# A change to a kernel

A Trainium2 kernel in Tile. Each change is traced through the code before it is run; then its result is given, and at the end why.

## The inputs

From the reference program:

~~~python
D_MODEL = 2048
BATCH = 1
SEQ = 512
DEPTH = 1
DEC_BATCH = 8
DEC_SEQ = 1
PAST_LEN = 2048
PAGE_SIZE = 128
N_META = 16
HEAD_DIM = 64
N_Q_HEADS = 16
N_KV_HEADS = 4
Q_PER_KV = N_Q_HEADS // N_KV_HEADS
ATTN_WIDTH = N_Q_HEADS * HEAD_DIM
KV_WIDTH = N_KV_HEADS * HEAD_DIM
WINDOW = 128
BLOCK = 128
ROPE_THETA = 10000.0
SSM_WIDTH = D_MODEL // 2
SSM_GROUP = 16
N_SSM_GROUPS = SSM_WIDTH // SSM_GROUP
SSM_STATE = 64
EPS = 1e-6
Q_END = ATTN_WIDTH
K_END = Q_END + KV_WIDTH
V_END = K_END + KV_WIDTH
ZA_END = V_END + ATTN_WIDTH
U_END = ZA_END + SSM_WIDTH
ZS_END = U_END + SSM_WIDTH
GA_END = ZS_END + D_MODEL
IN_WIDTH = GA_END + D_MODEL
IN_SPLITS = (Q_END, K_END, V_END, ZA_END, U_END, ZS_END, GA_END)
kernel_name = "hybrid_swa_sink_s5_meta_decode_step"
~~~

The reference program's inputs, by name, type and shape:

~~~text
x_prompt: float32 [1, 512, 2048]
x_sample: float32 [8, 1, 2048]
cache_win_k: float32 [1, 8, 128, 4, 64]
cache_win_v: float32 [1, 8, 128, 4, 64]
cache_meta_k: float32 [1, 8, 16, 4, 64]
cache_meta_v: float32 [1, 8, 16, 4, 64]
state_ssm_re: float32 [1, 8, 64, 64]
state_ssm_im: float32 [1, 8, 64, 64]
meta_tokens: float32 [16, 2048]
norm_gain: float32 [1, 2048]
w_in: float32 [1, 2048, 8704]
q_norm_gain: float32 [1, 64]
k_norm_gain: float32 [1, 64]
sinks: float32 [1, 16]
a_re: float32 [1, 64, 64]
a_im: float32 [1, 64, 64]
log_dt: float32 [1, 64]
b_re: float32 [1, 64, 64, 16]
b_im: float32 [1, 64, 64, 16]
c_re: float32 [1, 64, 16, 64]
c_im: float32 [1, 64, 16, 64]
d_skip: float32 [1, 1024]
w_glu: float32 [1, 1024, 1024]
b_glu: float32 [1, 1024]
w_attn_out: float32 [1, 1024, 2048]
w_ssm_out: float32 [1, 1024, 2048]
w_out: float32 [1, 2048, 2048]
~~~

## The kernel

This version passes the check below. Parts that the changes do not touch are left out, as marked.

~~~python
import math
from contextlib import ExitStack
import numpy as np
import concourse.bass as bass
import concourse.tile as tile
from concourse import mybir
F32 = mybir.dt.float32
F32R = mybir.dt.float32r
I32 = mybir.dt.int32
AF = mybir.ActivationFunctionType
ALU = mybir.AluOpType
AX = mybir.AxisListType
P = 128
L = 66
NB = 2
NC = 132
CH = 268
def bc(ap, axis, n):
    a = ap.unsqueeze(axis)
    s = list(a.shape)
    s[axis] = n
    return a.to_broadcast(s)
class Mostly:
    def __init__(self, a, b):
        self.a, self.b = a, b
    def __getattr__(self, name):
        return getattr(self.a if name in ("tensor_tensor", "tensor_scalar", "tensor_copy", "memset") else self.b, name)
def acc_exp(v, pool, out, x, n):
    c = pool.tile([P, n], F32, name="ex_c")
    k = pool.tile([P, n], F32, name="ex_k")
    r = pool.tile([P, n], F32, name="ex_r")
    q = pool.tile([P, n], F32, name="ex_q")
    ki = pool.tile([P, n], I32, name="ex_i")
# ... lines 34 to 46 left out
def cmul(v, pool, out, a, br, bi, sh, tag):
    n = int(np.prod(sh))
    pat = {1: "p (r a) -> p r a", 2: "p (r a b) -> p r a b"}[len(sh)]
    kw = dict(zip("ab", sh))
    t1 = pool.tile([P, 2 * n], F32, name=tag + "1").rearrange(pat, r=2, **kw)
    t2 = pool.tile([P, 2 * n], F32, name=tag + "2").rearrange(pat, r=2, **kw)
    v.tensor_tensor(out=t1, in0=a, in1=bc(br, 1, 2), op=ALU.mult)
    v.tensor_tensor(out=t2, in0=a, in1=bc(bi, 1, 2), op=ALU.mult)
    v.tensor_tensor(out=out[:, 0], in0=t1[:, 0], in1=t2[:, 1], op=ALU.subtract)
    v.tensor_tensor(out=out[:, 1], in0=t1[:, 1], in1=t2[:, 0], op=ALU.add)
KEPT = (("prm", (3, 32)), ("lam", (2, 32)), ("lamp", (2, 4, 32)), ("Fk", (8, 32)), ("nF", (2, 32)), ("r4", (32,)),
        ("T6", (2, 32, 6)), ("T11", (2, 32, 11)), ("car", (2, 32)))
NKEPT = sum(int(np.prod(s)) for _, s in KEPT)
def shaped(ap, sh):
    n = "abc"[:len(sh)]
    return ap if len(sh) == 1 else ap.rearrange(f"p ({' '.join(n)}) -> p {' '.join(n)}", **dict(zip(n, sh)))
class Places:
    def __init__(self, flats, spots):
        self.free, self.spots, self.at = [[f, 0] for f in flats], dict(spots), {}
    def take(self, n):
        for f in self.free:
            if f[1] + n <= f[0].shape[1]:
                f[1] += n
                return f[0][:, f[1] - n:f[1]]
        raise ValueError("no place")
    def tile(self, shape, dt, name=None):
        n = int(np.prod(shape[1:]))
        if name not in self.at:
            spot = self.spots.get(name)
            if spot:
                base, o = spot
                if base not in self.at:
                    self.at[base] = self.take(self.spots[base, "size"])
                self.at[name] = self.at[base][:, o:]
            else:
                self.at[name] = self.take(n)
        t = self.at[name][:, 0:n]
        return shaped(t if dt == F32 else t.bitcast(dt), shape[1:])
# ... lines 85 to 98 left out
def kept(ap):
    r, o = {}, 0
    for nm, sh in KEPT:
        n = int(np.prod(sh))
        r[nm] = shaped(ap[:, o:o + n], sh)
        o += n
    r["Fre"], r["nFre"], r["nFim"] = r["Fk"][:, 0], r["nF"][:, 0], r["nF"][:, 1]
    return r
def ssm_prep(nc, K, tmp, psum, dram, R, ident, a_prm, later):
# ... lines 108 to 110 left out
    are, aim, ldt = prm[:, 0], prm[:, 1], prm[:, 2]
    dt = tmp.tile([P, 32], F32, name="dt")
    acc_exp(v, tmp, dt, ldt, 32)
    yield 3.0
    x = tmp.tile([P, 32], F32, name="xr")
    v.tensor_tensor(out=x, in0=are, in1=dt, op=ALU.mult)
    rho = tmp.tile([P, 32], F32, name="rho")
    acc_exp(v, tmp, rho, x, 32)
    th = tmp.tile([P, 32], F32, name="th")
# ... lines 120 to 122 left out
    n = tmp.tile([P, 2, 32], F32, name="sc_n")
    k = tmp.tile([P, 2, 32], F32, name="sc_k")
    r = tmp.tile([P, 2, 32], F32, name="sc_r")
    s = tmp.tile([P, 2, 32], F32, name="sc_s")
    q = tmp.tile([P, 2, 32], F32, name="sc_q")
# ... lines 128 to 149 left out
    e1 = tmp.tile([P, 2, 32], F32, name="e1")
# ... lines 151 to 154 left out
    g = tmp.tile([P, 2, 32], F32, name="f_g")
    m2 = tmp.tile([P, 32], F32, name="f_m")
    t = tmp.tile([P, 32], F32, name="f_t")
# ... lines 158 to 163 left out
    naim = tmp.tile([P, 32], F32, name="f_n")
    v.tensor_scalar(out=naim, in0=aim, scalar1=-1.0, scalar2=None, op0=ALU.mult)
    Fq = tmp.tile([P, 2, 32], F32, name="f_q")
# ... lines 167 to 180 left out
    ft = psum.tile([P, 512], F32, name="tr")
    fts = tmp.tile([P, 2, P], F32, name="fts")
# ... lines 183 to 189 left out
    FD = dram.tile([8, 32, P], F32, name="FD")
# ... lines 191 to 197 left out
    def norm(z, sh, tag):
        nn = int(np.prod(sh))
        a = tmp.tile([P, 2 * nn], F32, name=tag + "a").rearrange("p (r a) -> p r a", r=2)
        zz = z.rearrange("p r a b -> p r (a b)") if len(sh) == 2 else z
        v.tensor_tensor(out=a, in0=zz, in1=zz, op=ALU.mult)
        v.tensor_tensor(out=a[:, 0], in0=a[:, 0], in1=a[:, 1], op=ALU.add)
        v.tensor_scalar(out=a[:, 0], in0=a[:, 0], scalar1=-0.5, scalar2=1.5, op0=ALU.mult, op1=ALU.add)
        v.tensor_tensor(out=zz, in0=zz, in1=bc(a[:, 0], 1, 2), op=ALU.mult)
    def powers(tab, z, cnt, tag):
# ... lines 207 to 209 left out
        for i in range(3):
            nz = tmp.tile([P, 2, 32], F32, name=f"{tag}z{i}")
# ... lines 212 to 226 left out
    for n in ("z2", "z4"):
        nz = tmp.tile([P, 2, 32], F32, name=n)
# ... lines 229 to 231 left out
    Z = tmp.tile([P, 2, 32], F32, name="Z")
    cmul(v, tmp, Z, zs[2], zs[1][:, 0], zs[1][:, 1], (32,), "c32_")
    Zs = yield from powers(T11, Z, 11, "zb")
    c = tmp.tile([P, 2, 32], F32, name="zc")
    c2 = tmp.tile([P, 2, 32], F32, name="zc2")
# ... lines 237 to 242 left out
def ssm_states(nc, cst, pool, R, a_h0):
    v = nc.vector
    A0, N0 = (cst.tile([P, 32, 2, 8], F32, name=n) for n in ("A0", "N0"))
    nc.sync.dma_start(out=A0, in_=a_h0)
    R["A0"], R["N0"] = A0, N0
    R["sst"] = cst.tile([P, 32, 2, 8], F32, name="sst")
    R["pst"] = cst.tile([P, 32, 2], F32, name="pst")
# ... lines 250 to 253 left out
    t1, t2 = (pool.tile([P, 2, 512], F32, name=n, bufs=1)[:, 0].rearrange("p (a r s) -> p a r s", a=32, r=2) for n in ("rt1", "rt2"))
# ... lines 255 to 260 left out
def ssm_consts(nc, pool, dram, R, D, ub, a_bT, a_bN, a_cT, e32, d_skip, later, free):
    v = nc.vector
    ps = slice(4 * ub, 4 * ub + 4)
    f4 = pool.tile([P, 2, 512], F32, name="f4", bufs=1)
# ... lines 265 to 267 left out
    bN = pool.tile([P, 4, 2, 32], F32, name="bN", bufs=1)
    nc.sync.dma_start(out=bN, in_=a_bN[:, ps])
    c = pool.tile([P, 4, 2, 32], F32, name="c", bufs=1)
# ... lines 271 to 273 left out
    t1 = pool.tile([P, 4, 2, 4, 32], F32, name="ct1", bufs=1)
    t2 = pool.tile([P, 4, 2, 4, 32], F32, name="ct2", bufs=1)
    s1 = pool.tile([P, 4, 2, 32], F32, name="s1", bufs=1)
    s2 = pool.tile([P, 4, 2, 32], F32, name="s2", bufs=1)
    bb = pool.tile([P, 4, 2, 32], F32, name="bb", bufs=1)
    def times(dst, src, x):
        nc.scalar.activation(out=dst, in_=src, func=AF.Copy, scale=x)
# ... lines 281 to 296 left out
    B = pool.tile([P, 2, 512], F32, name="B")
    nc.sync.dma_start(out=B, in_=a_bT[ub])
    CL = pool.tile([P, 4, 2, 5, 32], F32, name="CL")
# ... lines 300 to 302 left out
    r1 = pool.tile([P, 2, 512], F32, name="rt1", bufs=1)
    r2 = pool.tile([P, 2, 512], F32, name="rt2", bufs=1)
# ... lines 305 to 326 left out
    k0 = pool.tile([P, P], F32, name="k0", bufs=1)
    nc.scalar.copy(out=k0[:, 32:P], in_=kp[:, 32:P])
    v.scalar_tensor_tensor(out=k0[:, 0:32], in0=e32, scalar=d_skip[:, ub:ub + 1], in1=kp[:, 0:32], op0=ALU.mult, op1=ALU.add)
    kD = dram.tile([P, P], F32, name="kD4", bufs=2)
# ... lines 331 to 334 left out
    tab = pool.tile([P, 2, 4, L], F32, name="tab")
    x = R["T11"][:, :, ps]
    y = R["T6"][:, :, ps]
    t1 = pool.tile([P, 4, 11, 6], F32, name="rt1", bufs=1)
    t2 = pool.tile([P, 4, 11, 6], F32, name="rt2", bufs=1)
    tv = tab.rearrange("p r a (i j) -> p r a i j", j=6)
    def outer(dst, i, j):
        v.tensor_tensor(out=dst, in0=bc(x[:, i], 3, 6), in1=bc(y[:, j], 2, 11), op=ALU.mult)
# ... lines 343 to 357 left out
def ssm_load(nc, U, uD):
    src = uD.rearrange("(a q) c -> q a c", a=4)
    for r in range(4):
        s, c = divmod(r, 2)
        rows, o = U[32 * r:32 * r + 32], c * CH
        nc.gpsimd.dma_start(out=rows[:, :, 12:8 + NC], in_=src[:, :, o + 8 + 128 * s:o + 136 + 128 * s])
        nc.gpsimd.dma_start(out=rows[:, :, 8:12], in_=src[:, :, o + 4 * s:o + 4 * s + 4])
    for rows, k in ((U[0:32], 0), (U[96:128], 8 + NC)):
        for c in range(2):
            nc.gpsimd.dma_start(out=rows[:, :, k + 4 * c:k + 4 * c + 4], in_=src[:, :, c * CH + 264:c * CH + CH])
def ssm_block(nc, pool, R, D, ub, y_out, later):
    v = nc.vector
    U, T = R["U"][ub % 2], R["T"][ub % 2]
    w = pool.tile([P, NB, 4, 2, L], F32, name="w", bufs=1)
    H = R["H"]
# ... lines 373 to 377 left out
    def place(h, i, e):
        if (h, i) == (1, 0):
            return bu[2][:, 140 * e:140 * e + 140]
        return bu[e][:, 280:420] if h else bu[i][:, 140 * e:140 * e + 140]
# ... lines 382 to 389 left out
    for h in range(2):
        p1 = pool.tile([P, 2, 2, NB, L], F32, name="p1", tag="rt1", bufs=1)
        p2 = pool.tile([P, 2, 2, NB, L], F32, name="p2", tag="rt2", bufs=1)
# ... lines 393 to 408 left out
    for n in range(NB):
        if n:
            g = w[:, n - 1, :, :, L - 1]
            k1 = pool.tile([P, 4, 2], F32, name="k1", bufs=1)
            k2 = pool.tile([P, 4, 2], F32, name="k2", bufs=1)
# ... lines 414 to 422 left out
    for n in range(NB):
        t1 = pool.tile([P, 4, 2, L], F32, name="rt1", bufs=1)
        t2 = pool.tile([P, 4, 2, L], F32, name="rt2", bufs=1)
# ... lines 426 to 445 left out
    ga = pool.tile([P, 4, 140], F32, name="g", bufs=1)
# ... lines 447 to 464 left out
NEG = -1.0e30
def rsqrt_dve(nc, pool, out, v_, shape, tag, end="t", iters=3):
    v = nc.vector
    t = pool.tile(shape, F32, name=tag + end)
    oi, vi = out.bitcast(I32), v_.bitcast(I32)
    v.tensor_scalar(out=oi, in0=vi, scalar1=1, scalar2=None, op0=ALU.arith_shift_right)
    v.tensor_scalar(out=oi, in0=oi, scalar1=-1.0, scalar2=1597463007.0, op0=ALU.mult, op1=ALU.add)
    for _ in range(iters):
        v.tensor_tensor(out=t, in0=v_, in1=out, op=ALU.mult)
        v.scalar_tensor_tensor(out=t, in0=t, scalar=-0.5, in1=out, op0=ALU.mult, op1=ALU.mult)
        v.scalar_tensor_tensor(out=out, in0=t, scalar=1.5, in1=out, op0=ALU.add, op1=ALU.mult)
def sample_heads(nc, pool, dram, smc, idn, raw, rk, rq, ps, later):
    v = nc.vector
    x, sw, rb = (pool.tile([P, 12, 8], F32, name=n, bufs=1) for n in ("x12", "s12", "r12"))
    qs, kvs = (pool.tile([P, n, 8], F32, name=nm, bufs=1) for nm, n in (("qs", 8), ("kvs", 4)))
# ... lines 480 to 508 left out
    qt = pool.tile([64, P], F32, name="qt", bufs=1)
    kt = pool.tile([32, P], F32, name="kt", bufs=1)
    nc.scalar.copy(out=qt, in_=ps[0:64, 0:128])
    nc.scalar.copy(out=kt, in_=ps[0:32, 128:256])
    qD = dram.tile([8, 8, P], F32, name="qD")
    kD = dram.tile([2, 8, 2, P], F32, name="kD")
# ... lines 515 to 520 left out
class Attn:
    def __init__(self, nc, pool, psum, dram, C, oT, gates, raw, rk, rq, later):
        self.nc, self.pool, self.psum, self.dram, self.C, self.oT = nc, pool, psum, dram, C, oT
        self.KH = [pool.tile([P, 4, 144], F32R, name=f"KH{i}", bufs=1) for i in range(4)]
        self.KL = [pool.tile([P, 4, 144], F32R, name=f"KL{i}", bufs=1) for i in range(4)]
        self.VV = pool.tile([P, 4, 256], F32, name="V", bufs=1)
        self.V = [self.VV[:, i] for i in range(4)]
        self.Vm = pool.tile([P, 256], F32, name="Vm", bufs=1)
        self.pm = pool.tile([P, 4, P], F32, name="pm", bufs=1)
        for t in (self.Vm, self.pm):
            nc.gpsimd.memset(t[64:128], 0.0)
        self.raw, self.rk, self.rq, self.gates = raw, rk, rq, gates
        self.QT, self.D = {}, {}
        self.held, self.later = None, later
    def load(self, i, W, row):
        nc, pool = self.nc, self.pool
        cs = slice(CH - W, CH)
        sb = pool.tile([P, 2, W], F32, name="sb")
        nc.sync.dma_start(out=sb, in_=self.raw[i][:, :, cs])
        sw = pool.tile([P, 2, W], F32, name="sw")
# ... lines 541 to 543 left out
        rb = pool.tile([P, 2 * W], F32, name="rb")
# ... lines 545 to 547 left out
    def load_q(self, kv):
        self.pre = [self.load(4 + n, 260, lambda h: self.rq[2 * n + h]) for n in (2 * kv, 2 * kv + 1)]
# ... lines 550 to 568 left out
    def keys(self, k_out):
# ... lines 570 to 572 left out
        for e in range(2):
            sb = yield from self.rope(rows[e], CH, self.C["kg"], self.C["kgs"])
            nc.sync.dma_start(out=k_out[e], in_=sb)
            for h in range(2):
                kv, own = 2 * e + h, slice(64 * h, 64 * h + 64)
                M = bc(sb[own, :, 0:8], 1, 4)
                def tm(t, part):
                    a = t[part]
                    b = a[:, :, 16:144].rearrange("p b (c s i) -> p c b s i", c=2, s=2)
                    return (b[:, 0], b[:, 1], a[:, :, 0:16].rearrange("p b (c i) -> p b c i", c=2))
                T = [sb[own, c, 8:264].rearrange("p (s b i) -> p b s i", s=2, b=4) for c in range(2)]
                KH, KL = self.KH[kv], self.KL[kv]
# ... lines 585 to 592 left out
    def values(self, e):
        nc, pool = self.nc, self.pool
        sb = pool.tile([P, 2, CH], F32, name="sv")
        nc.sync.dma_start(out=sb, in_=self.raw[2 + e])
        yield None
        vb = pool.tile([P, 4, P], F32, name="vb", tag=("po", "pp")[e], bufs=1)
# ... lines 599 to 601 left out
        mt = pool.tile([P, 4, 2, 8], F32, name="mt", bufs=1)
# ... lines 603 to 605 left out
        with self.later():
            ps, pm = (self.psum.tile([P, 512], F32, name=n) for n in ("tr", "wg"))
# ... lines 608 to 614 left out
    def queries(self, kv):
        nc, v = self.nc, self.nc.vector
        for j in range(2):
            sb = yield from self.rope(self.pre[j], 260, self.C["qg"], self.C["qgs"], True)
            for h in range(2):
                q = self.pool.tile([P, 4, P], F32R, name=f"QT{2 * j + h}", bufs=1)
# ... lines 621 to 627 left out
    def scores(self, kv, b):
        nc, pool, v, C = self.nc, self.pool, self.nc.vector, self.C
        KH = self.KH[kv].rearrange("p b k -> p (b k)")
        KL = self.KL[kv].rearrange("p b k -> p (b k)")
        k0 = 144 * (b - 1) + 16 if b else 0
        S = pool.tile([P, 4, 145], F32, name="S")
        nc.gpsimd.tensor_copy(out=S[:, :, 144], in_=C["sink"][:, 4 * kv:4 * kv + 4])
        for j in range(2):
            ps = self.psum.tile([P, 2, 512], F32, name="aux")
# ... lines 637 to 646 left out
    def softmax(self, kv, S):
        nc, pool, v, C = self.nc, self.pool, self.nc.vector, self.C
        m = pool.tile([P, 4], F32, name="m")
        v.tensor_reduce(out=m, in_=S, axis=AX.X, op=ALU.max)
        v.tensor_scalar(out=m, in0=m, scalar1=-0.125, scalar2=None, op0=ALU.mult)
        den = pool.tile([P, 4], F32, name="den")
# ... lines 653 to 656 left out
        Pn = pool.tile([P, 4, P], F32, name="Pn", bufs=1)
        Pm = pool.tile([P, 4, 16], F32, name="Pm", bufs=1)
# ... lines 659 to 662 left out
    def turn(self, kv, b, Pn, Pm):
        nc, pool, v, C = self.nc, self.pool, self.nc.vector, self.C
        ps, pv = (self.psum.tile([P, 512], F32, name=n) for n in ("tr", "wg"))
# ... lines 666 to 668 left out
        po = pool.tile([P, 4, P], F32, name="po", bufs=1)
# ... lines 670 to 674 left out
        if b:
            pp = pool.tile([P, 4, P], F32, name="pp", bufs=1)
# ... lines 677 to 679 left out
    def weigh(self, kv, b, pv, parts):
        nc = self.nc
        for i, (V, pr) in enumerate(parts):
            for e in range(2):
                nc.tensor.matmul(pv[64 * e:64 * e + 64, 0:256], lhsT=V, rhs=pr[:, e::2],
                                 start=(i == 0), stop=(i == len(parts) - 1))
        for x in range(2):
            o, g = (t[:, :, 0:256].rearrange("p c (s b i) -> p b c s i", s=2, b=4)[:, b]
                    for t in (self.oT[:, 2 * kv + x], self.zr[:, x]))
            nc.vector.tensor_tensor(out=o, in0=pv[:, 128 * x:128 * x + 128].rearrange("p (c s i) -> p c s i", c=2, s=2),
                                    in1=g, op=ALU.mult)
    def gate(self, kv):
        self.zr = self.pool.tile([P, 2, 2, 260], F32, name="zr", bufs=1)
        self.nc.sync.dma_start(out=self.zr.rearrange("p x c w -> p x (c w)"),
                               in_=self.gates[2 * kv:2 * kv + 2].rearrange("x p w -> p x w"))
    def blocks(self, kv, last):
        for b in range(4):
# ... lines 697 to 699 left out
            with self.later():
                S = self.scores(kv, b)
# ... lines 702 to 710 left out
            if b == 0:
                self.gate(kv)
                ks = slice(64 * kv, 64 * kv + 64)
                dv = self.pool.tile([P, 3, 64], F32, name="dV", bufs=1)
# ... lines 715 to 720 left out
            with self.later():
                parts = self.turn(*self.held, *self.P)
            yield 0.8
            yield None
            with self.later():
                self.weigh(*self.held, *parts)
    def sample(self, qD, kD, a_sink, a_kc, a_vc):
        nc, pool, v = self.nc, self.pool, self.nc.vector
        qv, vn = (pool.tile([P, 64], F32, name=n, bufs=1) for n in ("qv", "vn"))
        sk = pool.tile([P, 1], F32, name="sk", bufs=1)
        nc.gpsimd.dma_start(out=qv, in_=qD.rearrange("s b (e d) -> (s b e) d", e=2))
        nc.gpsimd.dma_start(out=sk, in_=a_sink)
        for r in range(4):
            nc.gpsimd.dma_start(out=vn[r::4], in_=kD[1].rearrange("s b (e d) -> (s b e) d", e=2))
        NK, CK = 144, 9
        s = pool.tile([P, NK], F32, name="ssc", bufs=1)
        new = kD[0].rearrange("s b (e d) -> (s b e) d", e=2)
        for c in range(16):
            t = pool.tile([P, CK, 64], F32, name="cache")
            n = CK if c < 15 else CK - 1
            nc.gpsimd.dma_start(out=t[:, 0:n], in_=a_kc[:, c * CK:c * CK + n])
            if n < CK:
                for r in range(4):
                    nc.gpsimd.dma_start(out=t[r::4, n], in_=new)
            v.tensor_tensor(out=t, in0=t, in1=bc(qv, 1, CK), op=ALU.mult)
            v.tensor_reduce(out=s[:, c * CK:(c + 1) * CK], in_=t, axis=AX.X, op=ALU.add)
            yield 1.5
        m = pool.tile([P, 4], F32, name="m")
        v.tensor_reduce(out=m[:, 0:1], in_=s, axis=AX.X, op=ALU.max)
        v.scalar_tensor_tensor(out=m[:, 0:1], in0=m[:, 0:1], scalar=0.125, in1=sk, op0=ALU.mult, op1=ALU.max)
        v.tensor_scalar(out=m[:, 1:2], in0=m[:, 0:1], scalar1=-1.0, scalar2=None, op0=ALU.mult)
        nc.scalar.activation(out=s, in_=s, func=AF.Exp, bias=m[:, 1:2], scale=0.125, accum_out=m[:, 2:3])
        nc.scalar.activation(out=m[:, 3:4], in_=sk, func=AF.Exp, bias=m[:, 1:2])
        v.tensor_tensor(out=m[:, 2:3], in0=m[:, 2:3], in1=m[:, 3:4], op=ALU.add)
        v.reciprocal(out=m[:, 2:3], in_=m[:, 2:3])
        v.tensor_scalar(out=s, in0=s, scalar1=m[:, 2:3], scalar2=None, op0=ALU.mult)
        o = pool.tile([P, 2, 64], F32, name="o_s", bufs=1)
        for c in range(16):
            t = pool.tile([P, 4, NK - 1], F32, name="cache")
            self.after = nc.gpsimd.dma_start(out=t, in_=a_vc[:, 4 * c:4 * c + 4]).ins
            v.tensor_tensor(out=t, in0=t, in1=bc(s[:, 0:NK - 1], 1, 4), op=ALU.mult)
            v.tensor_reduce(out=o[:, 0, 4 * c:4 * c + 4], in_=t, axis=AX.X, op=ALU.add)
            yield 1.5
        v.scalar_tensor_tensor(out=o[:, 0], in0=vn, scalar=s[:, NK - 1:NK], in1=o[:, 0], op0=ALU.mult, op1=ALU.add)
        v.tensor_copy(out=o[:, 1], in_=o[:, 0])
        yield None
        zs = pool.tile([P, 8, 2, 4], F32, name="zs", tag="qv", bufs=1)
        for c in range(2):
            nc.gpsimd.dma_start(out=zs[:, :, c], in_=self.gates[:, :, 260 * c + 256:260 * c + 260].rearrange("b p w -> p b w"))
        ps = self.psum.tile([P, 2, 512], F32, name="aux")
        with self.later():
            nc.tensor.transpose(out=ps[:, 0, 0:128], in_=o.rearrange("p a d -> p (a d)"), identity=self.C["idn"])
        for e in range(2):
            part = slice(64 * e, 64 * e + 64)
            src = ps[part, 0, 0:128].rearrange("p (c j b e) -> p e b c j", c=2, j=4, e=2)[:, e]
            for c in range(2):
                v.scalar_tensor_tensor(out=self.oT[part, :, c, 256:260], in0=src[:, :, c], scalar=4.0, in1=zs[part, :, c],
                                       op0=ALU.mult, op1=ALU.mult)
        yield 0.0
NUNIT = 176
BUDGET = 5.8
GBUDGET = 0.4
BUDGET2, BUDGET3, BUDGET4 = 5.2, 2.8, 4.2
HIGH = 4000
ATTC = (("kg", 1), ("kgs", 1), ("qg", 1), ("qgs", 1), ("mown", P), ("mprev", P), ("bd64", 4), ("sink", 16))
NXR = 10
NWARM = 9
NA, NQ = 4, 13
XORDER = list(range(16, 24)) + list(range(16)) + list(range(32, 40)) + list(range(24, 32)) + list(range(40, 48))
ORDER1 = [(k, 0) for k in "xuhuhuhhuhhuhhuhhuhhu"]
for _k in "hu":
    for _n, _i in enumerate([i for i, o in enumerate(ORDER1) if o[0] == _k]):
        ORDER1[_i] = (_k, _n)
class Background:
    def __init__(self, tc, lanes=3):
        self.tc, self.after = tc, ()
        self.lanes = [[] for _ in range(lanes)]
        self.credit, self.fair, self.cap = 0.0, True, 3.0
    def add(self, gen, lane=0):
        self.lanes[lane].append(gen)
    def step(self, budget):
        self.credit = min(self.credit, self.cap) + budget
        ways = list(self.lanes)
        while any(ways) and self.credit > 0:
            for q in ways if self.fair else ways[:1]:
                if not q or self.credit <= 0:
                    continue
                try:
                    with ExitStack() as st:
                        for ins in self.after:
                            st.enter_context(self.tc.issue_after(ins))
                        cost = next(q[0])
                except StopIteration:
                    q.pop(0)
                    continue
                if cost is None:
                    ways = [w for w in ways if w is not q]
                    break
                self.credit -= cost
            ways = [w for w in ways if w]
    def drain(self):
        while any(self.lanes):
            self.step(1e6)
        self.credit = 0.0
class Stream:
    def __init__(self, tc, nc, pool, w, ahead=2):
        self.tc, self.nc, self.pool, self.w, self.ahead = tc, nc, pool, w, ahead
        self.made, self.i, self.parts, self.limit = 0, 0, {}, NUNIT
    def tiles(self, i, pool=None):
        raw = (pool or self.pool).tile([P, 8, P], F32, name="raw", bufs=3)
        hi = (pool or self.pool).tile([P, 8, P], F32R, name="whi", bufs=3)
        lo = (pool or self.pool).tile([P, 8, P], F32R, name="wlo", bufs=3)
        self.parts[i] = (hi, lo)
        return raw, hi, lo
    def piece(self, i, t, ks):
        nc = self.nc
        raw, hi, lo = (a[:, ks] for a in t)
        nc.sync.dma_start(out=raw, in_=self.w[i][:, ks])
        nc.scalar.copy(out=hi, in_=raw)
        self.dve = nc.vector.tensor_tensor(out=lo, in0=raw, in1=hi.bitcast(F32), op=ALU.subtract).ins
    def make(self, i):
        with self.tc.high_priority(offset=HIGH):
            self.piece(i, self.tiles(i), slice(0, 8))
    def fill(self, n):
        while self.made < min(self.limit, self.i + n):
            self.make(self.made)
            self.made += 1
    def get(self, ahead=None):
        self.fill(1 + (self.ahead if ahead is None else ahead))
        self.i += 1
        return self.parts.pop(self.i - 1)
class Quads:
    LOADS = (0, 1, 2, None, 3, None, None)
    SUMS = ((), (), ((1, 2),), ((1, 0), (2, 0)), ((1, 3),), (), ())
    SRC = (0, 1, 1, 1, 1, 3, 2)
    def __init__(self, tc, nc, w, first, n, pool, more_raw, more_parts):
        self.tc, self.nc, self.w, self.first, self.n, self.pool = tc, nc, w, first, n, pool
        self.more, self.fourth, self.mr, self.mp = None, None, more_raw, more_parts
        self.loaded, self.made, self.i = 0, 0, 0
        self.raw, self.parts = {}, {}
    def load(self, upto):
        while self.loaded < min(upto, 4 * self.n):
# ... lines 863 to 868 left out
            t = pool.tile([P, 8, P], F32, name="raw", bufs=bufs)
# ... lines 870 to 873 left out
    def make(self, r):
# ... lines 875 to 881 left out
        pool, bufs = (self.pool, 3) if r % (3 + self.mp) < 3 else (self.more, self.mp)
        hi = pool.tile([P, 8, P], F32R, name="whi", bufs=bufs)
        lo = pool.tile([P, 8, P], F32R, name="wlo", bufs=bufs)
        with self.tc.high_priority(offset=HIGH):
# ... lines 886 to 891 left out
    def upto(self, n):
        while self.made < min(7 * self.n, n):
            self.make(self.made)
            self.made += 1
    def get(self, ahead=3):
        self.upto(self.i + 1 + ahead)
        self.i += 1
        return self.parts.pop(self.i - 1)
def trunk(tc, A, O):
    nc = tc.nc
    v = nc.vector
    PS, DR = bass.MemoryType.PSUM, bass.MemoryType.DRAM
    st = ExitStack()
    ent = st.enter_context
    cst = ent(tc.tile_pool(name="cst", bufs=1))
    wp = ent(tc.tile_pool(name="wp", bufs=2))
    ev = ent(tc.tile_pool(name="ev", bufs=2))
    dram = ent(tc.tile_pool(name="dram", bufs=1, space=DR))
    auxc, mmc = (tc.tile_pool(name=n, bufs=b, space=PS) for n, b in (("auxp", 1), ("mmp", 2)))
    aux, mmp = auxc.__enter__(), mmc.__enter__()
    bg = Background(tc)
    bud = [BUDGET]
    ws = Stream(tc, nc, wp, A["w"])
    def const(name, pool=cst, dt=F32, bufs=None):
        t = pool.tile(list(A[name].shape), dt, name="k_" + name, bufs=bufs)
        nc.sync.dma_start(out=t, in_=A[name])
        return t
    R_ = cst.tile([P, 2, CH], F32, name="R")
    at = att = oT = orp = None
    gD = dram.tile([48, P, 520], F32, name="gD")
    yD = dram.tile([8, P, 520], F32, name="yD")
    warm = cst.tile([P, 1], F32, name="warm")
    nc.gpsimd.memset(warm, 0.0)
    nc.scalar.activation(out=warm, in_=warm, func=AF.Tanh)
    xn = tc.tile_pool(name="xn", bufs=1)
    xp = xn.__enter__()
    xh, xl = (xp.tile([P, 8, 3, CH], F32R, name=n) for n in ("xh", "xl"))
    quarter = {}
    def quarters():
        for t, n in ((xh, "xhq"), (xl, "xlq")):
            quarter[id(t)] = xp.tile([P, 8, CH], F32R, name=n)
    quarters()
    def xk(t, kt, c, w0):
        if (kt % 2, c) == (0, 1):
            return quarter[id(t)][:, kt // 2, w0:CH]
        return t[:, kt // 2, (0, 1 + c)[kt % 2], w0:CH]
# ... lines 938 to 953 left out
    def mm(n, hi_of, lo_of, w0, budget=None, after=None, pool=None, name=None):
        ps = pool.tile([P, 2, 512], F32, name=name) if pool else mmp.tile([P, 2, 512], F32, name="mm")
        W = CH - w0
# ... lines 957 to 971 left out
    def mm_x(w0, **kw):
        return mm(2, lambda k, c: xk(xh, k, c, w0), lambda k, c: xk(xl, k, c, w0), w0, **kw)
    def flat(t):
        return t.rearrange("p c w -> p (c w)")
    def halves(t):
        return t.rearrange("p (c w) -> p c w", c=2)
    nx = 0
    def xblock(**kw):
        nonlocal nx
        i, nx = XORDER[nx], nx + 1
        ps = mm_x(8, **kw)
        with tc.high_priority(offset=HIGH):
            evac(i, ps)
    def evac(i, ps, z=None):
        z = z or ev.tile([P, 2, 260], F32, name="z")
        v.tensor_tensor(out=z, in0=ps, in1=R_[:, :, 8:CH], op=ALU.mult)
        if not 16 <= i < 32:
            nc.scalar.activation(out=z, in_=z, func=AF.Tanh, scale=0.5)
        else:
            t = ev.tile([P, 2, 260], F32, name="t")
            nc.scalar.activation(out=t, in_=z, func=AF.Tanh, scale=0.5)
            v.scalar_tensor_tensor(out=z, in0=t, scalar=1.0, in1=z, op0=ALU.add, op1=ALU.mult)
        nc.sync.dma_start(out=gD[i], in_=flat(z))
    with tc.tile_pool(name="xld", bufs=2, side="right") as xld:
        ones = xld.tile([P, P], F32, name="ones", bufs=1)
        v.memset(ones, 1.0)
        wt = aux.tile([P, 512], F32, name="tr")
        for _ in range(NWARM):
            nc.tensor.matmul(wt[:, 0:P], lhsT=ones, rhs=ones, start=True, stop=True)
        acc = xld.tile([P, 2, CH], F32, name="acc", bufs=1)
        def square(kt):
            sq = acc if kt == 0 else xld.tile([P, 2, CH], F32, name="xsq")
            nc.scalar.activation(out=sq, in_=xrs[kt], func=AF.Square)
            if kt:
                v.tensor_tensor(out=acc, in0=acc, in1=sq, op=ALU.add)
        def keep(i, ps):
            t = xld.tile([P, 2, CH], F32, name="xr", bufs=NXR)
            with tc.high_priority(offset=HIGH):
                nc.scalar.copy(out=t[:, :, 0:260], in_=ps)
            early.append((i, t[:, :, 0:260]))
        xrs, early = [], []
        NB0 = 3
        ps3 = [aux.tile([P, 2, 512], F32, name="aux")] + [mmp.tile([P, 2, 512], F32, name="mm") for _ in range(2)]
        gain = cst.tile([P, 16], F32, name="gain")
        pieces = {0: 1, 1: 1, 2: 2, 4: 4, 8: 4, 12: 4}
        for kt in range(16):
            xr = xld.tile([P, 2, CH], F32, name="xr", bufs=NXR)
# ... lines 1019 to 1044 left out
        rp = [aux.tile([P, 512], F32, name=n) for n in ("tr", "wg")]
        toks = [(i, 128 * i, min(128, 2 * CH - 128 * i)) for i in range(5)]
        var = xld.tile([P, 5], F32, name="var", bufs=1)
        rt = xld.tile([P, 5], F32, name="rt", bufs=1)
# ... lines 1049 to 1056 left out
        for i, t0, n in toks:
            dg = xld.tile([P, P], F32, name="dg")
# ... lines 1059 to 1064 left out
        for i, t in early:
            evac(XORDER[i], t)
        nx = NB0 + 2
    C = {"idn": idn}
    e32, dsk, bglu, smc = const("e32"), const("dsk"), const("bglu"), const("smc")
    sp, Ds = None, {}
    ready, done, uDs = -1, 0, {}
    def ssm_sets():
        nonlocal ready
        for ub in range(8):
            Ds[ub] = {}
            yield from ssm_consts(nc, sp, dram, S, Ds[ub], ub, A["bT"], A["bN"], A["cT"], e32, dsk,
                                  lambda: tc.issue_after(bg.last), lambda: ub - 2 not in Ds)
            ready = ub
    def load_u():
        for ub in sorted(uDs):
            if ub < done + 2:
                ssm_load(nc, S["U"][ub % 2], uDs.pop(ub))
    def ssm(ub):
        nonlocal done
        while ready < ub:
            yield None
        yield from ssm_block(nc, sp, S, Ds[ub], ub, yD[ub], lambda: tc.issue_after(bg.last))
        del Ds[ub]
        done = ub + 1
        load_u()
    rawD = dram.tile([12, P, 2, CH], F32, name="rawD")
    skD, rkD = (dram.tile([4, 2 * CH], F32, name=n) for n in ("skD", "rkD"))
    sqD, rqD = (dram.tile([16, 520], F32, name=n) for n in ("sqD", "rqD"))
    C["sel"] = const("sel")
    sqs = []
    def heads(i):
        W = CH if i < 4 else 260
        ps = mm_x(CH - W)
        sb = ev.tile([P, 2, W], F32, name="z")
        with tc.high_priority(offset=HIGH):
# ... lines 1101 to 1105 left out
        sq = ev.tile([P, 2, W], F32, name="t")
        nc.scalar.activation(out=sq, in_=sb, func=AF.Square)
        sqs.append(sq)
        if i % 2:
            if "ax" not in S:
                S["ax"] = aux.tile([P, 2, 512], F32, name="aux")
# ... lines 1112 to 1117 left out
            ss = ev.tile([P, W], F32, name="z")
# ... lines 1119 to 1123 left out
    def head_norms():
        for src, dst, p, n in ((skD, rkD, 67, 32), (sqD, rqD, P, 65)):
            r1 = ev.tile([p, n], F32, name="z")
            r2 = ev.tile([p, n], F32, name="z")
            flat2 = lambda t: t.rearrange("a b -> (a b)").rearrange("(p n) -> p n", n=n)
            nc.sync.dma_start(out=r1, in_=flat2(src))
            v.tensor_scalar(out=r1, in0=r1, scalar1=1.0 / 64, scalar2=1e-6, op0=ALU.mult, op1=ALU.add)
            rsqrt_dve(nc, ev, r2, r1, [p, n], "t", "")
            nc.sync.dma_start(out=flat2(dst), in_=r2)
    smp = []
    def samples():
        smp.extend((yield from sample_heads(nc, sp, dram, smc, C["idn"], rawD, rkD, rqD, S["ax"][:, 1, P:],
                                            lambda: tc.issue_after(bg.last))))
    def product(bank, W, x, first, ps=range(8)):
        for p in ps:
            for (wt, e, f, l) in ((W[0], 0, True, False), (W[0], 1, False, False), (W[1], 0, False, True)):
                m = nc.tensor.matmul(bank, lhsT=wt[:, p], rhs=x(p, e), start=first and f and p == 0,
                                     stop=l and p == 7, skip_group_check=not first and len(ps) == 8)
        bg.last = m.ins
    def quad(qs, x, banks, y, done, late=False, step=lambda: None):
# ... lines 1144 to 1146 left out
        def keep3(n):
            with tc.high_priority(offset=HIGH):
                nc.scalar.activation(out=kept[n][0], in_=first[n][0], func=AF.Copy, scale=kept[n][1])
        W = [qs.get() for n in range(4)] if late else []
# ... lines 1151 to 1167 left out
        with tc.high_priority(offset=HIGH):
# ... lines 1169 to 1173 left out
        with tc.high_priority(offset=HIGH):
# ... lines 1175 to 1178 left out
        with tc.high_priority(offset=HIGH):
# ... lines 1180 to 1182 left out
    tauc = tc.tile_pool(name="tau", bufs=1, side="right")
    tau = tauc.__enter__()
    tbc = tc.tile_pool(name="tb", bufs=1, side="right")
    tb = tbc.__enter__()
    tt = [tau.tile([P, 2, 4, 260], F32R, name=f"tau{p}") for p in range(8)]
    def taus():
        xgs = []
        def load(p):
            if p < 8:
                xgs.append(tb.tile([P, 2, 2, CH], F32, name="xg", bufs=4))
                nc.sync.dma_start(out=xgs[p], in_=A["x"][:, 2 * p:2 * p + 2])
        for p in range(3):
            load(p)
        yield 0.0
        for p in range(8):
            load(p + 3)
            xg = xgs[p]
            for k in range(2):
                nc.scalar.activation(out=xg[:, k], in_=xg[:, k], func=AF.Copy, scale=gain[:, 2 * p + k:2 * p + k + 1])
            T = tb.tile([P, 4, 260], F32, name="T", bufs=2)
            b = xg.rearrange("p k c w -> p (k c) w")[:, :, 8:CH]
            v.tensor_tensor(out=T[:, 0:3:2], in0=b[:, 0:4:3], in1=bc(b[:, 1], 1, 2), op=ALU.subtract)
            v.scalar_tensor_tensor(out=T[:, 1], in0=T[:, 0], scalar=-1.0, in1=b[:, 3], op0=ALU.mult, op1=ALU.subtract)
            v.tensor_tensor(out=T[:, 3], in0=T[:, 1], in1=b[:, 2], op=ALU.add)
            nc.scalar.copy(out=tt[p][:, 0], in_=T)
            yield 1.6
            v.tensor_tensor(out=tt[p][:, 1], in0=T, in1=tt[p][:, 0].bitcast(F32), op=ALU.subtract)
            yield 1.2
    bg.add(taus())
    qs = Quads(tc, nc, A["w"], ws.i + 2 * NA, NQ, wp, 3, 2)
    ws.limit = qs.first
    for i in range(NA):
        if i == NA - 1:
            bg.drain()
            tbc.__exit__(None, None, None)
            qrc = tc.tile_pool(name="qr", bufs=1, side="right")
            qs.more = qrc.__enter__()
            qs.load(3)
            xblock(after=lambda h: qs.upto(1 + h))
        else:
            xblock()
    mmc.__exit__(None, None, None)
    prc = tc.tile_pool(name="prf", bufs=1, space=PS)
    prp = prc.__enter__()
    def xpart(k, c):
        return lambda p, e: xk((xh, xl)[e], 2 * p + k, c, 8)
    xs = [xpart(0, 0), xpart(1, 0), xpart(1, 1)] + [lambda p, e, n=n: tt[p][:, e, n] for n in range(4)]
    S = {}
    flats = [xp.tile([P, 8 * CH], F32, name="work", tag=n) for n in ("xhq", "xlq")]
    bg.add(ssm_prep(nc, kept(flats[0][:, 0:NKEPT]), Places([flats[1], flats[0][:, NKEPT:]], spots()), aux, dram, S, C["idn"],
                    A["prm"], lambda: tc.issue_after(bg.last)))
    kD = dram.tile([P, NKEPT], F32, name="kept")
    def again():
        nc.sync.dma_start(out=kD, in_=flats[0][:, 0:NKEPT])
        quarters()
        raw = [qs.more.tile([P, 8, P], F32, name="raw", bufs=3).rearrange("p k n -> p (k n)") for _ in range(3)]
        raw = [raw[n // 3][:, CH * (n % 3):CH * (n % 3) + CH] for n in range(8)]
        for n, r in enumerate(raw):
            nc.sync.dma_start(out=r, in_=A["x"][:, 2 * n, 1])
        yield 0.0
        yield None
        for n, r in enumerate(raw):
            list(xkeep(2 * n, r, 1))
            yield 0.5
    for q in range(NQ):
        if q == NQ - 1:
            bg.drain()
        y = [ev.tile([P, 2, 260], F32, name="zt"[q % 2]) for n in range(2)]
        banks = {k: prp.tile([P, 512], F32, name=f"pr{(q + n) % 4}")[:, 0:260] for n, k in enumerate("bdca")}
        if q == 0:
            banks["b"] = aux.tile([P, 2, 512], F32, name="aux")[:, 0, 0:260]
        i0, nx, nst = nx, nx + 2, 0
        def step():
            nonlocal nst
            nst += 1
            if (q, nst) == (NQ - 1, 3):
                bg.add(again())
            bg.step(GBUDGET if q < NQ - 1 else 1.2)
            if q == NQ - 1:
                if nst == 1:
                    ws.i = ws.made = qs.first + 4 * NQ
                    ws.limit = NUNIT
                if nst > 4:
                    ws.fill(nst - 4)
        quad(qs, xs, [banks[k] for k in "abcd"], y, lambda n: evac(XORDER[i0 + n], y[n], y[n]), step=step)
    prc.__exit__(None, None, None)
    mmc = tc.tile_pool(name="mmp", bufs=2, space=PS)
    mmp = mmc.__enter__()
    qrc.__exit__(None, None, None)
    tauc.__exit__(None, None, None)
    bg.drain()
    scst = tc.tile_pool(name="scst", bufs=1, side="right")
    sc = scst.__enter__()
    kt_ = sc.tile([P, NKEPT], F32, name="kept")
    nc.sync.dma_start(out=kt_, in_=kD)
    S.update(kept(kt_))
    for n_, (kind, n) in enumerate(ORDER1):
        kw = {} if n_ else dict(pool=aux, name="aux")
        if kind == "x":
            xblock(**kw)
            continue
        if kind == "h":
            heads(n)
            if n == 11:
                head_norms()
                bg.add(samples(), lane=2)
            continue
        if sp is None:
            spool = tc.tile_pool(name="ssm", bufs=2, side="right")
            sp = spool.__enter__()
            S["T"] = [sp.tile([P, 4, P], F32, name="T") for _ in range(2)]
            S["U"] = [sp.tile([P, 4, 16 + NC], F32, name="U") for _ in range(2)]
            for T, U in zip(S["T"], S["U"]):
                for t in (T[32:64, :, 0:32], T[64:128, :, 0:64], T[96:128, :, 64:96], U[32:64, :, 0:8], U[64:128, :, 0:8],
                          U[0:64, :, 8 + NC:], U[64:96, :, 8 + NC:]):
                    nc.gpsimd.memset(t, 0.0)
            S["H"] = sp.tile([P, 4, 2, 9 + NC], F32, name="H", bufs=1)
            S["d0"] = [sp.tile([P, 8, L], F32, name="d0") for _ in range(2)]
            for t in (S["H"][:, :, :, 8], *(d[:, :, 0] for d in S["d0"])):
                nc.gpsimd.memset(t, 0.0)
            S["ax"] = S.get("ax") or aux.tile([P, 2, 512], F32, name="aux")
            S["bu"] = [aux.tile([P, 512], F32, name=n) for n in ("tr", "wg")] + [S["ax"][:, 0]]
            S["kp"] = S["ax"][:, 1, 0:P]
            bg.add(ssm_states(nc, sc, sp, S, A["h0"]), lane=1)
            bg.add(ssm_sets(), lane=1)
        ps = mm_x(0, **kw)
        uf = sp.tile([P, 2, CH], F32, name="uf", bufs=1)
        with tc.high_priority(offset=HIGH):
            v.tensor_tensor(out=uf, in0=ps, in1=R_, op=ALU.mult)
        uD = dram.tile([P, 2 * CH], F32, name="uD", bufs=8)
# ... lines 1313 to 1316 left out
    def attention():
# ... lines 1318 to 1324 left out
        orp = ent(tc.tile_pool(name="orp", bufs=1, side="right"))
        oT = orp.tile([P, 8, 2, 260], F32, name="oT")
        att = tc.tile_pool(name="att", bufs=2, side="right")
# ... lines 1328 to 1337 left out
        C["neg"] = ap.tile([P, 1], F32, name="neg", bufs=1)
        nc.gpsimd.memset(C["neg"], NEG)
        at = Attn(nc, ap, aux, dram, C, oT, gD[24:32], rawD, rkD, rqD, lambda: tc.issue_after(bg.last))
# ... lines 1341 to 1357 left out
    bg.fair, bg.cap = False, 2.0
    bud[0] = BUDGET2
    bg.add(attention())
    def part(ts):
        return lambda k, c: ts[k][:, 260 * c:260 * c + 260]
    def pieces(t, n):
        return [t[:, i] for i in range(n)]
    def in_place(name, tags):
        return sum((pieces(xp.tile([P, n, 520], F32R, name=name + t[2:], tag=t), n) for t, n in zip(tags, (12, 4))), [])
    def split(src, hi, lo):
        nc.scalar.copy(out=hi, in_=src)
        v.tensor_tensor(out=lo, in0=src, in1=hi.bitcast(F32), op=ALU.subtract)
    def attended():
# ... lines 1371 to 1376 left out
        late = tc.tile_pool(name="late", bufs=1, side="right")
        a2 = late.__enter__().tile([P, 16, 520], F32R, name="A2")
# ... lines 1379 to 1383 left out
    late, parts = None, {}
    while nx < 47:
        xblock()
    ps = mmp.tile([P, 2, 512], F32, name="mm")
# ... lines 1388 to 1392 left out
    with tc.high_priority(offset=HIGH):
# ... lines 1394 to 1401 left out
    with tc.high_priority(offset=HIGH):
        evac(47, ps[:, :, 0:260])
    bud[0] = BUDGET3
    v.tensor_scalar(out=bglu, in0=bglu, scalar1=0.5, scalar2=None, op0=ALU.mult)
    Y2 = in_place("Y2", ("xh", "xhq"))
    for b in range(8):
        yr = ev.tile([P, 520], F32, name="t")
        zr = ev.tile([P, 520], F32, name="z")
# ... lines 1410 to 1413 left out
        with tc.high_priority(offset=HIGH):
            t = ev.tile([P, 2, 260], F32, name="t")
            nc.scalar.activation(out=t, in_=ps, func=AF.Tanh, scale=0.25, bias=bglu[:, b:b + 1])
            v.scalar_tensor_tensor(out=zr, in0=flat(t), scalar=1.0, in1=zr, op0=ALU.add, op1=ALU.mult)
            split(zr, Y2[b], Y2[8 + b])
    bud[0] = BUDGET4
    sD = dram.tile([16, P, 520], F32, name="sD")
    for i in range(16):
        gs = ev.tile([P, 2, 260], F32, name="t")
        nc.sync.dma_start(out=flat(gs), in_=gD[i])
        ps = mm(1, part(Y2), part(Y2[8:]), 8)
        with tc.high_priority(offset=HIGH):
            z = ev.tile([P, 2, 260], F32, name="z")
# ... lines 1427 to 1431 left out
    cbp = ent(tc.tile_pool(name="cbp", bufs=1))
    cb = []
    qs = Quads(tc, nc, A["w"], NUNIT, 8, wp, 4, 2)
    qs.fourth = ent(tc.tile_pool(name="fourth", bufs=1))
    for i in range(16):
        p = i // 2
        ga = ev.tile([P, 2, 260], F32, name="t")
        nc.sync.dma_start(out=flat(ga), in_=gD[32 + i])
        sd = ev.tile([P, 2, 260], F32, name="z")
        nc.sync.dma_start(out=flat(sd), in_=sD[i])
        if i % 2 == 0:
            T0 = cbp.tile([P, 4, 260], F32, name="T0")
# ... lines 1444 to 1448 left out
        with tc.high_priority(offset=HIGH):
# ... lines 1450 to 1453 left out
            c = (cbp if p else orp).tile([P, 2, 7, 260], F32R, name=f"cb{p}", tag=f"cb{p}" if p else "oT")
            cb.append(c)
            nc.scalar.copy(out=c[:, 0, 0:3], in_=T0[:, 0:3])
            T1 = cbp.tile([P, 4, 260], F32, name="T1")
# ... lines 1458 to 1464 left out
    qs.more = ent(tc.tile_pool(name="rwp", bufs=1, side="right"))
    mmc.__exit__(None, None, None)
    prc = tc.tile_pool(name="prp", bufs=1, space=PS)
    prp = prc.__enter__()
    for j in range(0, 16, 2):
        xr, y = [], []
        for n in range(2):
            xr.append(ev.tile([P, 2, 260], F32, name="t"))
            nc.sync.dma_start(out=xr[n], in_=A["x"][:, j + n, :, 8:CH])
            y.append(ev.tile([P, 2, 260], F32, name="z"))
        banks = {k: prp.tile([P, 512], F32, name=f"pr{(j // 2 + n) % 4}")[:, 0:260] for n, k in enumerate("bdca")}
        if j == 0:
            banks["b"] = aux.tile([P, 2, 512], F32, name="aux")[:, 0, 0:260]
        def done(n):
            v.scalar_tensor_tensor(out=y[n], in0=y[n], scalar=1.0 / 16, in1=xr[n], op0=ALU.mult, op1=ALU.add)
            nc.sync.dma_start(out=O["y"][j + n], in_=flat(y[n]))
# ... lines 1481 to 1484 left out
def _cols():
    import numpy as np
    halves = []
    for c in range(2):
        t = [np.arange(2 * s + c, 528, 4) for s in range(2)]
        halves += [t[0][:4], t[1][:4], t[0][4:], t[1][4:], np.arange(528 + 4 * c, 532 + 4 * c)]
    return np.concatenate(halves)
# ... lines 1492 to 1509 left out
def _layout(i):
# ... lines 1511 to 1514 left out
    X = np.concatenate([i["meta_tokens"], i["x_prompt"][0], i["x_sample"][:, 0]])
    h["x"] = cc(X[_cols()].T.reshape(16, P, 2, CH).transpose(1, 0, 2, 3))
    h["gain"] = cc(i["norm_gain"][0].reshape(16, P).T)
    def units(w, a, b):
        w = w[:, a:b]
        nk, nb = w.shape[0] // 1024, w.shape[1] // P
        return w.reshape(nk, 8, P, nb, P).transpose(3, 0, 2, 1, 4).reshape(nb * nk, P, 1024)
# ... lines 1522 to 1525 left out
    def quads(m):
        n = m.shape[1] // 256
        m = m.reshape(8, 2, P, n, 2, P).transpose(3, 4, 1, 2, 0, 5)
        return np.stack([m[:, 0, 0], m[:, 1, 1], m[:, 1, 0], m[:, 0, 1]], 1).reshape(4 * n, P, 1024)
    xw = np.concatenate([w[:, a:b] for a, b in ((6656, 8704), (3584, 4608), (1536, 2560), (4608, 6656))], 1)
    xw = xw.reshape(2048, 48, P)[:, XORDER]
    x = list(np.concatenate([gs, zs, za, ga]).reshape(48, 2, P, 1024)[XORDER])
    n0 = 5 + NA
    parts = [np.stack([x.pop(0) for _ in range(3)], 1).reshape(6, P, 1024)] + [x.pop(0) for _ in range(n0 - 3)]
    parts.append(quads(xw[:, n0:n0 + 2 * NQ].reshape(2048, 256 * NQ)))
    del x[:2 * NQ]
    heads = np.concatenate([k, va, q])
    for kind, n in ORDER1:
        parts.append(x.pop(0) if kind == "x" else (u if kind == "u" else heads)[2 * n:2 * n + 2])
    parts += x + [units(i["w_glu"][0], 0, 1024)]
# ... lines 1541 to 1553 left out
    h["ssk"] = cc(np.tile(i["sinks"][0], 8)[:, None])
# ... lines 1555 to 1559 left out
    def st(a):
        return a[0].reshape(32, 2, 64).transpose(1, 2, 0).reshape(P, 32)
# ... lines 1562 to 1578 left out
_OUTS = {"y": (16, P, 520), "k": (2, P, 2, CH), "v": (2, P, 2, CH), "pst": (P, 32, 2), "sst": (P, 32, 2, 8),
# ... lines 1580 to 1599 left out
def kernel(**inputs):
# ... lines 1601 to 1604 left out
    A, O = {}, {}
    for k, a in arrays.items():
        A[k] = nc.dram_tensor("in_" + k, a.shape, mybir.dt.from_np(a.dtype), kind="ExternalInput").ap()
    for k, s in _OUTS.items():
        O[k] = nc.dram_tensor("out_" + k, s, F32, kind="ExternalOutput").ap()
# ... lines 1610 to 1614 left out
~~~

## The check

Each version is built for the chip and then run in the instruction-level simulator with its race detector on. The run must end, and the outputs must be finite and agree with the reference within bounds. A version can fail by a data race, a semaphore race, a deadlock, NaN or inf, wrong values, a read of memory that it has not written, or a refusal by the build. The simulator fills memory that was never written with NaN and refuses most reads of bytes that still belong to an earlier tile. Tile gives a tile its slot at its first write; tiles of one tag take their slots in the order in which the code first writes them, while other ready work may be reordered; a deadlock over slots is found when the kernel is built.

## Change 1, to the kernel above

~~~diff
--- before.py
+++ after.py
@@ -1247,7 +1247,7 @@
     for q in range(NQ):
         if q == NQ - 1:
             bg.drain()
-        y = [ev.tile([P, 2, 260], F32, name="zt"[q % 2]) for n in range(2)]
+        y = [ev.tile([P, 2, 260], F32, name="zt"[q % 2 * (nx < 31)]) for n in range(2)]
         banks = {k: prp.tile([P, 512], F32, name=f"pr{(q + n) % 4}")[:, 0:260] for n, k in enumerate("bdca")}
         if q == 0:
             banks["b"] = aux.tile([P, 2, 512], F32, name="aux")[:, 0, 0:260]
~~~

### Trace

1. The diff has one hunk, in the `for q in range(NQ)` loop. The name, and so the tag, of the two `y` tiles in pool `ev` (bufs=2) changes from `"zt"[q % 2]` to `"zt"[q % 2 * (nx < 31)]`. Touched: tags `z` and `t` of `ev`. Shape, dtype, PSUM banks and DRAM indices stay as they were.

2. Value of the index. `%` and `*` bind equally from the left, so it is `(q % 2) * (nx < 31)`, an int of 0 or 1, legal for the string. The count `nx` is set by `nx = NB0 + 2` = 5. `NA` = 4 calls of `xblock` make it 9. In the loop `i0, nx, nst = nx, nx + 2, 0` comes after the `y` line, so at that line nx = 9 + 2q.
   - q=0: nx=9, `z`. q=1: nx=11, `t`, unchanged.
   - q=9: nx=27, `t`. q=10: nx=29, `z`.
   - q=11: nx=31, comparison false, `z` where it was `t`.
   - q=12: nx=33, `z` as before.
   Only q=11 changes.

3. Which units q=11 handles: i0=31, so XORDER[31] and XORDER[32]. XORDER holds 16..23 at positions 0-7, 0..15 at 8-23, 32..39 at 24-31, then 24..31. The units are 39 and 24. Unit 39 takes the first branch of `evac` (Tanh in place). Unit 24 takes `t = ev.tile([P, 2, 260], F32, name="t")` and then the `scalar_tensor_tensor` into z. The gD rows written depend on i, not on the tag.

4. Does unit 24 lack a `t` slot? Before, both `t` slots were held by `y` of q=11, and the temporary needed y[0] to be released first. Now `y` sits in `z`, and the last users of `t` are the q=9 tiles, whose last reads are `nc.sync.dma_start(out=gD[i], in_=flat(z))` for q=9. Those are earlier in the code. The new form demands less of tag `t`.

5. Does `z` run short? q=10, 11 and 12 now each take two `z` tiles from two slots. y[0] of q=11 needs y[0] of q=10 released. The q=10 tiles end with their gD DMA inside `evac`, called through `done` from `quad`, an ordinary call (no `yield from`) that returns before q=11 starts. Whether `quad` itself takes a `z` or `t` tile lies in omitted lines. The printed last phase answers that for slots: for every j both `y` tiles are `name="z"`, consecutive j reuse them, and both `xr` tiles in `t` stay live until `done`. So `quad` runs there with all four slots held by its caller, with `z` used back to back.

6. Can background work interleave a `z` or `t` tile that stays live across q=10..12? `taus` uses `tb` and was drained at i = NA-1. `ssm_prep` takes its temporaries from `Places` over `flats`, and its `psum` and `dram` arguments are other pools. `again` uses `qs.more` for `raw`; its `xkeep` is omitted, so nothing is claimed about its temporaries, but q=12 had `z` tiles before as well. `samples`, `head_norms` and `heads` come later. No printed holder of `z` spans the region.

7. Can the added wait close a cycle? The first write of q=11's y waits for q=10's gD DMA. That needs q=10's Tanh on ScalarE and the multiply on VectorE, which need q=10's matmuls. All precede q=11 in code. Weight loads under `high_priority` may move ahead on the sync queue, but their raw slots free through hi/lo conversions and matmuls. The `wp` and `qr` pools are unaffected, and the last phase has the same chain of consecutive `z` tiles with the same `Quads` machinery. Evacuation of `pr` banks may be later, which costs time only.

8. Reuse of the bytes. Slot release of q=10's tiles depends on all accessors, the outgoing DMA included, and a DMA has landed only at its full semaphore count, as the Trainium skill's DMA page states. Tile generates that wait for the new occupant, so q=11's first write cannot overtake the read by the DMA. The same holds for q=12 after q=11.

9. Space: tag `z` already holds [P, 2, CH] tiles in `heads` (2·268·4 = 2144 bytes), and y needs 2080 bytes. Both tags exist with bufs=2, so the pool does not grow. Engines and operands are unchanged: float32 in SBUF.

10. Weighing. The riskiest new access is the first write of q=11's `y` into a `z` slot of q=10, closed by the ordering of tile releases after the gD DMA and matched by the all-`z` last phase. Values are untouched, since only a buffer moves. The residual doubt is the hidden body of `quad` and the build's scheduling. The forecast is a pass, with perhaps a small stall at q=11 and q=12.

Verdict before the run: it passes the check (chance of passing: 94 in 100).

### Result

The version passed the check. It also gave the right result on a Trainium2 chip.

## Why change 1 passed

A near version deadlocked:

~~~text
DeadlockException: Deadlock detected!
Tile t_4850 (needed by I-4851, InstActivation from kernel.py::992) is waiting for a slot of tag 't' (without tag= or offset=, a tile's tag is its name) of pool 'ev' (bufs=2); all of that tag's slots are held by t_4660, t_4661.
Tile whi_5583 (needed by I-5586, InstTensorCopy from kernel.py::839) is waiting for a slot of tag 'whi' (without tag= or offset=, a tile's tag is its name) of pool 'wp' (bufs=3); all of that tag's slots are held by whi_5228, whi_5369, whi_5487.
[cut]
~~~

From that version to this one:

~~~diff
--- before.py
+++ after.py
@@ -779,14 +779,14 @@
         yield 0.0
 NUNIT = 176
-BUDGET = 7.4
+BUDGET = 5.8
 GBUDGET = 0.4
-BUDGET2, BUDGET3, BUDGET4 = 7.4, 4.0, 5.8
+BUDGET2, BUDGET3, BUDGET4 = 5.2, 2.8, 4.2
 HIGH = 4000
 ATTC = (("kg", 1), ("kgs", 1), ("qg", 1), ("qgs", 1), ("mown", P), ("mprev", P), ("bd64", 4), ("sink", 16))
 NXR = 10
 NWARM = 9
-NA, NQ = 4, 16
+NA, NQ = 4, 13
 XORDER = list(range(16, 24)) + list(range(16)) + list(range(32, 40)) + list(range(24, 32)) + list(range(40, 48))
-ORDER1 = [(k, 0) for k in "uhuuhuuhuhuhuhhhhhhh"]
+ORDER1 = [(k, 0) for k in "xuhuhuhhuhhuhhuhhuhhu"]
 for _k in "hu":
     for _n, _i in enumerate([i for i, o in enumerate(ORDER1) if o[0] == _k]):
@@ -1248,5 +1248,5 @@
         if q == NQ - 1:
             bg.drain()
-        y = [ev.tile([P, 2, 260], F32, name="zt"[q % 2]) for n in range(2)]
+        y = [ev.tile([P, 2, 260], F32, name="zt"[q % 2 * (nx < 31)]) for n in range(2)]
         banks = {k: prp.tile([P, 512], F32, name=f"pr{(q + n) % 4}")[:, 0:260] for n, k in enumerate("bdca")}
         if q == 0:
~~~

The tightest place is a quad whose `y` pair sits in tag `t` while its units take the `else` branch of `evac`. That branch asks for `t = ev.tile([P, 2, 260], F32, name="t")` and then reads both `t` and `z`, so `y[n]` cannot be released before the temporary exists. XORDER positions 32 to 39 hold units 24 to 31, and q covers positions 9+2q and 10+2q.

In the near version `NQ` is 16. At q=13, positions 35 and 36 are units 27 and 28, and `"zt"[13 % 2]` puts both `y` tiles in `t`. With bufs=2 unit 27, the first to be evacuated, already needs a third slot, since neither `y` tile can be released before its own `evac`. The message fits: `t_4850`, needed by the InstActivation of `evac`, waits on the adjacent pair `t_4660`, `t_4661`, likely q=13's `y`. The `whi_5583` wait is likely downstream, since its slots free only as later matmuls run.

Here `NQ` = 13 ends at q=12, whose `y` is in `z`, and `* (nx < 31)` sends every q from 11 on to `z`. At q=11 (units 39 and 24) the old name also passed: unit 39 takes no temporary, so its tile frees first. The rule, bufs=2 per tag with a slot held until its tile's last access, fits the code and the message.

The trace in hindsight. The forecast was right. Step 4 decided it: with `y` in `z`, the new form "demands less of tag `t`", and it saw that unit 24's temporary formerly needed `y[0]` released. Steps 2, 3 and 9 recount correctly (nx=31 at q=11, units 39 and 24, 2144 and 2080 bytes). Step 5 leans on the unseen body of `quad`, step 6 on that of `xkeep`; both say so. The pass settles those slot doubts, and the chip run gave the right result. The trace did not carry the expression past q=12, where q=13 shows what the edit is for.

To carry over. When tiles passed to a helper change tag, count for each trip the caller's live tiles of that tag plus the helper's own temporaries against bufs, including which trips take the branch that allocates.
